# Matrix multiplication followed by rotary position embedding over twelve heads

A Trainium2 kernel in Tile, and a series of changes to it. Each change is traced through the code, then its result is given.

The kernel runs 64 tiles of 128 rows in 16 groups of four, transposing `x` in fp16 on `pe` or `dve` and multiplying it by the fp16 weight into six PSUM banks; the last group also uses the two transpose banks. `rope` has `dve` multiply each bank range by cosine and signed sine into product buffers in `tq`, the spent raw weight or, for the last unit, an `xs` buffer, and `pool` (or `dve` near the end) adds the two products into one of five `ov` buffers. DMA stores on `act` and `sp` send `ov` columns to the output. Ordering between engines comes from `Flow`: `do` looks up the string keys in `reads` and `writes`, waits on the semaphore counts filed under them, and leaves out waits that `settle` finds already implied.

## The reference

~~~python
import numpy as np
def setup_inputs():
    batch, seq, hidden, n_heads = (16, 512, 768, 12)
    head_dim = hidden // n_heads
    return {'x': np.random.randn(batch, seq, hidden).astype(np.float32), 'weight': np.random.randn(hidden, hidden).astype(np.float32), 'cos': np.random.randn(seq, head_dim).astype(np.float32), 'sin': np.random.randn(seq, head_dim).astype(np.float32), 'n_heads': n_heads}
def reference(x: np.ndarray, weight: np.ndarray, cos: np.ndarray, sin: np.ndarray, n_heads: int) -> np.ndarray:
    batch, seq, hidden = x.shape
    head_dim = hidden // n_heads
    y = np.matmul(x, weight)
    y = y.reshape(batch, seq, n_heads, head_dim)
    y1, y2 = (y[..., :head_dim // 2].copy(), y[..., head_dim // 2:].copy())
    cos_exp = cos[np.newaxis, :, np.newaxis, :].copy()
    sin_exp = sin[np.newaxis, :, np.newaxis, :].copy()
    cos1, cos2 = (cos_exp[..., :head_dim // 2].copy(), cos_exp[..., head_dim // 2:].copy())
    sin1, sin2 = (sin_exp[..., :head_dim // 2].copy(), sin_exp[..., head_dim // 2:].copy())
    out1 = y1 * cos1 - y2 * sin1
    out2 = y2 * cos2 + y1 * sin2
    out = np.concatenate([out1, out2], axis=-1)
    return out.reshape(batch, seq, hidden).astype(np.float32)
import numpy as _np_drawn
_drawn = setup_inputs
def setup_inputs():
    _np_drawn.random.seed(54217700)
    return _drawn()
~~~

## The kernel

This version passes the check below.

~~~python
from contextlib import ExitStack
import numpy as np
import concourse.bass as bass
import concourse.tile as tile
from concourse import mybir
from concourse.bass import ds, ts
from concourse._compat import with_exitstack
FP32 = mybir.dt.float32
FP16 = mybir.dt.float16
MULT = mybir.AluOpType.mult
ADD = mybir.AluOpType.add
class Flow:
    def __init__(self, nc, tc):
        self.nc, self.tc = nc, tc
        self.eng = {
            "pe": nc.tensor, "dve": nc.vector, "act": nc.scalar,
            "pool": nc.gpsimd, "sp": nc.sync,
        }
        self.sems, self.count, self.known, self.order = {}, {}, {}, {}
        self.wrote, self.readby = {}, {}
        self.seen = {e: {} for e in self.eng}
    def sem(self, name):
        if name not in self.sems:
            self.sems[name] = self.tc.alloc_semaphore("f_" + name)
            self.count[name] = 0
        return self.sems[name]
    def do(self, e, make, reads=(), writes=(), dma=None, tick=True, after=0):
        need = {}
        for k in reads:
            for s, v in self.wrote.get(k, {}).items():
                need[s] = max(need.get(s, 0), v)
        for k in writes:
            for d in (self.wrote, self.readby):
                for s, v in d.get(k, {}).items():
                    need[s] = max(need.get(s, 0), v)
        if e == "pe":
            need.pop("pe", None)
            if after:
                need["pe"] = after
        waits = self.settle(e, need)
        for s, v in waits[:-1]:
            self.eng[e].wait_ge(self.sem(s), v)
        i = make(self.eng[e])
        if waits:
            s, v = waits[-1]
            i.wait_op(self.sem(s), v, "sem-ge")
        name, step = (dma, 16) if dma else (e, 1)
        self.sem(name)
        self.order[name] = len(self.order) + sum(self.count.values())
        at = self.count[name] + step
        if tick or dma:
            i.then_inc(self.sems[name], step)
            self.count[name] = at
            self.known[name, at] = dict(self.seen[e])
        for k in reads:
            d = self.readby.setdefault(k, {})
            d[name] = max(d.get(name, 0), at)
        for k in writes:
            self.wrote[k] = {name: at}
            self.readby[k] = {}
        return i
    def settle(self, e, need):
        seen = self.seen[e]
        left = [(s, v) for s, v in need.items() if seen.get(s, 0) < v]
        out = []
        for s, v in left:
            if any(
                (t, u) != (s, v) and self.known.get((t, u), {}).get(s, 0) >= v
                for t, u in left
            ):
                continue
            out.append((s, v))
        for s, v in left:
            seen[s] = max(seen.get(s, 0), v)
            for t, u in self.known.get((s, v), {}).items():
                seen[t] = max(seen.get(t, 0), u)
        return out
    def finish(self, e, keys):
        need = {}
        for k in keys:
            for d in (self.wrote, self.readby):
                for s, v in d.get(k, {}).items():
                    need[s] = max(need.get(s, 0), v)
        for s, v in sorted(self.settle(e, need), key=lambda q: self.order[q[0]]):
            self.eng[e].wait_ge(self.sem(s), v)
@with_exitstack
def kernel_body(
    ctx: ExitStack,
    tc: tile.TileContext,
    x: bass.AP,
    weight: bass.AP,
    cos: bass.AP,
    sin: bass.AP,
    n_heads: int,
    out: bass.AP,
):
    ctx.enter_context(tc.tile_critical(no_gpsimd_drain=True))
    nc = tc.nc
    f = Flow(nc, tc)
    do = f.do
    P = nc.NUM_PARTITIONS
    B, S, H = x.shape
    NH = int(n_heads)
    D = H // NH
    HD = D // 2
    R = 32
    NQ = P // R
    NT = H // (2 * P)
    SB = S // P
    QB = 4
    NG = B * SB // QB
    NTILE = QB * NG
    CHUNKS = [(t, e) for t in range(NT) for e in range(2)]
    LAST = NG - 1
    BLOCKS = {}
    for g in range(5, 15):
        BLOCKS[g, 1] = "pool" if g % 2 == 0 and g >= 4 else "sp"
    def sbuf(name, shape, dt):
        return nc.alloc_sbuf_tensor(name, shape, dt).ap()
    NX, NB, NBH, NC, NCP, NXT, NXP, NOV = 10, 3, 3, 5, 2, 8, 4, 5
    ident = sbuf("ident", [P, P], FP16)
    csn = sbuf("csn", [P, 2, SB, D], FP32)
    w_raw = sbuf("w_raw", [P, NT, 2, H], FP32)
    w_sb = sbuf("w_sb", [P, NT, 2, H], FP16)
    xs_b = [sbuf(f"xs{i}", [P, H], FP32) for i in range(NX)]
    xb_b = [sbuf(f"xb{i}", [P, 2 * H], FP32) for i in range(NB)]
    xh_b = [sbuf(f"xh{i}", [P, 2 * H], FP16) for i in range(NBH)]
    xc_b = [sbuf(f"xc{i}", [P, H], FP16) for i in range(NC)]
    xd_b = [sbuf(f"xd{i}", [P, 2 * H], FP16) for i in range(NCP)]
    xt_b = [sbuf(f"xt{i}", [P, NT, 2, P], FP16) for i in range(NXT)]
    xp_b = [sbuf(f"xp{i}", [P, 2 * H], FP16) for i in range(NXP)]
    tq_mem = sbuf("tq", [P, 6144], FP32)
    cold = tq_mem[:, 0:256].bitcast(FP16)
    sin_sb = tq_mem[:, 6144 - SB * D : 6144].rearrange("p (r d) -> p r d", d=D)
    w_flat = w_raw.rearrange("p t e n -> p (t e n)")
    W_HOME = [f"wr{t}{h}" for t, h in CHUNKS]
    def products(at, n, lo, hi):
        mem, base, name = (tq_mem, at, "tq") if at < 6144 else (w_flat, at - 6144, "tw")
        keys = {f"{name}{c // 256}" for j in range(2)
                for c in range(base + j * n + lo, base + j * n + hi, 256)}
        v = mem[:, base : base + 2 * n].rearrange("p (j n) -> p j n", j=2)
        return v[:, :, lo:hi], sorted(keys)
    HOMES0, HOMES, HOMESL = (0, 1024, 3072, 4096), (6144, 0, 3072), (0, 1024, 2048, 3072, 4096, 5120)
    ov_b = [sbuf(f"ov{i}", [P, QB * H], FP32) for i in range(NOV)]
    py = nc.alloc_psum_tensor("py", [P, 6 * 512], FP32).ap()
    pt2 = nc.alloc_psum_tensor("pt", [P, 2, 512], FP32).ap()
    pt_b = [pt2[:, i] for i in range(2)]
    HP = P // 2
    def ring(name, n, state={}):
        k = state.get((id(f), name), 0)
        state[id(f), name] = k + 1
        return k % n
    def copy(e, o, i_):
        return lambda eng: (
            eng.copy(out=o, in_=i_) if e == "act" else eng.tensor_copy(out=o, in_=i_)
        )
    def where(i):
        g, s = divmod(i, QB)
        return QB * (g // SB) + s, g % SB
    def pair_of(i):
        return i // QB, (i % QB) // 2
    def is_block(i):
        return pair_of(i) in BLOCKS
    xs, xc, xT = {}, {}, {}
    def load(i, e="sp"):
        b, r = where(i)
        k = ring("xs", NX)
        xs[i] = k
        do(e, lambda eng: eng.dma_start(
            out=xs_b[k], in_=x[b].rearrange("(p r) h -> r p h", r=SB)[r]),
            writes=[f"xs{k}"], dma=f"xs{k}")
    def load_quarter(gh, q):
        g, h = gh
        b, r = where(g * QB + 2 * h)
        e = BLOCKS[gh]
        src = x[b : b + 2].rearrange("b (j a r) (q k) -> r q a (b j) k", r=SB, a=R, q=NQ)
        if q == 0:
            xs[gh] = ring("xh", NBH) if e == "pool" else ring("xb", NB)
        k = xs[gh]
        name = f"xh{k}" if e == "pool" else f"xb{k}"
        buf = xh_b[k] if e == "pool" else xb_b[k]
        dst = buf.rearrange("p (j k) -> p j k", j=2 * NQ)
        do(e, lambda eng: eng.dma_start(out=dst[ts(q, R)], in_=src[r, q]),
           writes=[f"{name}q{q}"], dma=name)
    wv = weight.rearrange("(p t e) n -> t e p n", t=NT, e=2)
    def load_w(c, e="sp"):
        t, h = c
        do(e, lambda eng: eng.dma_start(out=w_raw[:, t, h], in_=wv[t, h]),
           writes=[f"wr{t}{h}"], dma=f"w{t}{h}")
    def cast_w(c, e):
        t, h = c
        do(e, copy(e, w_sb[:, t, h], w_raw[:, t, h]),
           reads=[f"wr{t}{h}"], writes=[f"w{t}{h}"])
    def cast(i, e):
        k = xs[i]
        c = ring("xc", NC)
        xc[i] = c
        do(e, copy(e, xc_b[c].rearrange("p (t m e) -> p t m e", t=NT, e=2),
                   xs_b[k].rearrange("p (m t e) -> p t m e", t=NT, e=2)),
           reads=[f"xs{k}"], writes=[f"xc{c}"])
    def turn(i, e):
        c = xc[i]
        k = ring("pt", 2)
        z = ring("xt", NXT)
        src = xc_b[c].rearrange("p (t m e) -> p t e m", t=NT, e=2)
        pt = pt_b[k].bitcast(FP16)[:, 0:H].rearrange("p (t e m) -> p t e m", t=NT, e=2)
        for t, h in CHUNKS:
            do("pe", lambda eng: eng.transpose(pt[:, t, h, :], src[:, t, h, :], ident),
               reads=[f"xc{c}", "ident"], writes=[f"pt{k}"], tick=(t, h) == CHUNKS[-1])
        do(e, copy(e, xt_b[z], pt), reads=[f"pt{k}"], writes=[f"xt{z}"])
        xT[i] = (lambda t, h: xt_b[z][:, t, h, :], f"xt{z}")
    def turn_rows(i, e):
        c = xc[i]
        z = ring("xt", NXT)
        src = xc_b[c].rearrange("p (t m e) -> p t e m", t=NT, e=2)
        pts = [pt_b[r].bitcast(FP16)[:, 0 : H // 2].rearrange(
            "p (t e m) -> p t e m", t=NT, e=2) for r in range(2)]
        for t, h in CHUNKS:
            for r in range(2):
                rows = ts(r, HP)
                do("pe", lambda eng: eng.transpose(
                    pts[r][:, t, h, :], src[rows, t, h, :], ident[rows, rows]),
                    reads=[f"xc{c}", "ident"], writes=[f"pt{r}"], tick=(t, h) == CHUNKS[-1])
        do(e, copy(e, xt_b[z].rearrange("p t e (r m) -> p r (t e) m", r=2),
                   pt2.bitcast(FP16)[:, :, 0 : H // 2].rearrange("p r (c m) -> p r c m", m=HP)),
           reads=["pt0", "pt1"], writes=[f"xt{z}"])
        xT[i] = (lambda t, h: xt_b[z][:, t, h, :], f"xt{z}")
    def cast_pair(gh, e="act"):
        k = xs[gh]
        c = ring("xd", NCP)
        xc[gh] = c
        do(e, copy(e, xd_b[c].rearrange("p (t j e) -> p t j e", t=NT, e=2),
                   xb_b[k].rearrange("p (j t e) -> p t j e", t=NT, e=2)),
           reads=[f"xb{k}q{q}" for q in range(NQ)], writes=[f"xd{c}"])
    def turn_pair(gh):
        g, h = gh
        z = ring("xp", NXP)
        dst = xp_b[z].bitcast(FP32)
        if BLOCKS[gh] == "pool":
            k = xs[gh]
            src = xh_b[k].bitcast(FP32).rearrange("p (j t) -> p t j", t=NT)
            rd = [f"xh{k}q{q}" for q in range(NQ)]
        else:
            c = xc[gh]
            src, rd = xd_b[c].bitcast(FP32), [f"xd{c}"]
        v = xp_b[z].rearrange("p (t m e) -> p t e m", t=NT, e=2)
        do("dve", lambda eng: eng.transpose(out=dst, in_=src), reads=rd, writes=[f"xp{z}"])
        for s in (0, 1):
            xT[g * QB + 2 * h + s] = (
                lambda t, e, s=s: v[:, t, e, ts(s, P)], f"xp{z}")
    def units(g):
        if g < LAST:
            cut = [2560] if g == LAST - 1 else []
            at = [0, 512, 1536, 2048] + cut + [3072]
            return [(c, z, py[:, c:z], [f"ps{b}" for b in range(c // 512, z // 512)],
                     "dve" if (g, c) == (LAST - 1, 2560) else "pool")
                    for c, z in zip(at, at[1:])]
        u = [(c, c + 512, py[:, c : c + 512], [f"ps{c // 512}"], "pool")
             for c in range(0, 2048, 512)]
        if g == LAST:
            for k, (home, bank) in enumerate([
                (py[:, 2048:2304], "ps4"), (py[:, 2560:2816], "ps5"),
                (pt_b[0][:, 0:256], "pt0"), (pt_b[1][:, 0:256], "pt1"),
            ]):
                c = 2048 + 256 * k
                u.append((c, c + 256, home, [bank], "pool" if k < 3 else "dve"))
        return u
    def pieces(g, s):
        out_, lo = [], s * H
        for c0, c1, ps, banks, _ in units(g):
            step = 512 if len(banks) > 1 else c1 - c0
            for k, b in enumerate(banks):
                a, z = max(lo, c0 + k * step), min(lo + H, c0 + (k + 1) * step)
                if a < z:
                    out_.append((a, z, ps[:, a - c0 : z - c0], b))
        return out_
    def mm_piece(i, piece, c, start, stop, tick):
        g, s = divmod(i, QB)
        a, z, ps, bank = piece
        get, key = xT[i]
        t, h = c
        do("pe", lambda eng: eng.matmul(
            ps, get(t, h), w_sb[:, t, h, a - s * H : z - s * H], start=start, stop=stop),
            reads=[key, f"w{t}{h}"], writes=[bank], tick=tick)
    LAG = 1024
    closed = {}
    def walk(pair, r):
        g, h = divmod(pair, 2)
        for bank in ((0, 1, 2) if r == 0 else (2, 0, 1)):
            opens = (r == 0) == (bank < 2)
            lo = h * 1536 + bank * 512
            parts = [(lo, lo + 512)] if bank != 1 else [(lo, lo + 256), (lo + 256, lo + 512)]
            for a, z in parts:
                i = g * QB + a // H
                for c in CHUNKS:
                    yield z - a, (g, i, a, z, r, c, opens,
                                  opens and (a, c) == (lo, CHUNKS[0]),
                                  c == CHUNKS[-1], z == lo + 512)
    def one(g, i, a, z, r, c, opens, start, ends, whole):
        s, rows, (t, h), bank = i % QB, ts(r, HP), c, a // 512
        get, key = xT[i]
        after = closed[g, bank] if not opens and c == CHUNKS[0] else 0
        do("pe", lambda eng: eng.matmul(
            py[:, a:z], get(t, h)[rows], w_sb[rows, t, h, a - s * H : z - s * H],
            start=start, stop=not opens and ends and whole, skip_group_check=True),
            reads=[key, f"w{t}{h}"], writes=[f"ps{bank}"], tick=ends, after=after)
        if ends and whole and opens:
            closed[g, bank] = f.count["pe"]
        if ends and whole and not opens:
            ready.setdefault(g, set()).add(bank)
    ready, roped = {}, set()
    lines = [[], []]
    at = [0, LAG]
    def both(upto):
        while True:
            n = [(at[r], r) for r in (0, 1) if lines[r]]
            if not n or min(n)[0] >= upto:
                return
            r = min(n)[1]
            cols, what = lines[r].pop(0)
            at[r] += cols
            one(*what)
            g = what[0]
            for u in units(g):
                k = g, u[0]
                if k not in roped and {b for b in range(u[0] // 512, u[1] // 512)} <= ready.get(g, set()):
                    roped.add(k)
                    rope(g, u)
    ov_of = {}
    late, between, tq_of = [], [], [0]
    def rope(g, u):
        c0, c1, ps, banks, adder = u
        w, r = c1 - c0, g % SB
        nh = w // D
        whole = 0 < g < LAST - 1 and (g, c0 // 1536) != (LAST - 2, 1)
        if adder == "dve" and g == LAST:
            k = len(late)
            tq, keys = xs_b[k][:, 0 : 2 * w].rearrange("p (j n) -> p j n", j=2), [f"xs{k}"]
        elif 0 < g < LAST:
            lo = c0 % 1536
            if lo == 0:
                tq_of[0] = HOMES[ring("tq", len(HOMES))]
            tq, keys = products(tq_of[0], 1536, lo, lo + w)
            if tq_of[0] >= 6144:
                keys = keys + W_HOME
        else:
            homes = HOMESL if g else HOMES0
            tq, keys = products(homes[ring(f"tq{g}", len(homes))], w, 0, w)
        do("dve", lambda eng: eng.tensor_tensor(
            out=tq.rearrange("p j (h d) -> p j h d", d=D),
            in0=ps.rearrange("p (h d) -> p h d", d=D)
            .unsqueeze(1).broadcast_to((P, 2, nh, D)),
            in1=csn[:, :, r, :].unsqueeze(2).broadcast_to((P, 2, nh, D)),
            op=MULT), reads=banks + ["csn"], writes=keys)
        if g not in ov_of:
            ov_of[g] = ring("ov", NOV)
        o = ov_of[g]
        if whole:
            if c0 % 1536 == 0:
                return
            c0, w = c0 - 512, 1536
            tq, keys = products(tq_of[0], 1536, 0, 1536)
        def add():
            do(adder, lambda eng: eng.tensor_tensor(
                out=ov_b[o][:, ds(c0, w)].rearrange("p (h t d) -> p h t d", t=2, d=HD),
                in0=tq[:, 0].rearrange("p (h t d) -> p h t d", t=2, d=HD),
                in1=tq[:, 1].rearrange("p (h t d) -> p h t d", t=2, d=HD)[:, :, ::-1, :],
                op=ADD), reads=[q for q in keys if q not in W_HOME], writes=[f"ov{o}c{c}" for c in range(c0, c1, 64)])
        if adder == "dve":
            (late if g == LAST else between).append(add)
        else:
            add()
        if g == LAST and c0 == 0:
            for more in between:
                more()
    def store(g, c0, c1, e):
        o = ov_of[g]
        b, r = where(g * QB)
        s0, s1 = c0 // H, -(-c1 // H)
        dst = out.rearrange("b (p r) h -> r p b h", r=SB)[r, :, b + s0 : b + s1]
        src = ov_b[o].rearrange("p (b h) -> p b h", b=QB)[:, s0:s1]
        if (c1 - c0) % H:
            dst = dst[:, 0, c0 - s0 * H : c1 - s0 * H]
            src = src[:, 0, c0 - s0 * H : c1 - s0 * H]
        do(e, lambda eng: eng.dma_start(out=dst, in_=src),
           reads=[f"ov{o}c{c}" for c in range(c0, c1, 64)], dma=f"ov{o}_{c0}")
    do("dve", lambda eng: eng.memset(cold, 0.0), writes=["tq0"])
    do("pool", lambda eng: eng.memset(ident, 0.0), writes=["ident"])
    do("pool", lambda eng: eng.affine_select(
        out=ident, in_=ident, compare_op=mybir.AluOpType.not_equal, fill=1.0,
        base=0, pattern=[[-1, P]], channel_multiplier=1), writes=["ident"])
    order = [0, 1, "w0", 2, "w1", "w2", 3, "w3", "w4", "w5"]
    for k in order:
        if isinstance(k, int):
            load(k)
        else:
            load_w(CHUNKS[int(k[1])])
    do("sp", lambda eng: eng.dma_start(
        out=csn[:, 0], in_=cos.rearrange("(p r) d -> p r d", r=SB)), writes=["cos"], dma="cos")
    do("sp", lambda eng: eng.dma_start(
        out=sin_sb, in_=sin.rearrange("(p r) d -> p r d", r=SB)), writes=["tq23"], dma="sin")
    fetch, quarters = [], []
    soon = [p for p in sorted(BLOCKS) if BLOCKS[p] == "sp"]
    for i in range(QB, NTILE):
        if soon and i >= max(2, soon[0][0] - 1) * QB:
            quarters += [(soon[0], q) for q in (0, 2, 1, 3)]
            soon.pop(0)
        if not is_block(i):
            fetch.append(i)
            if quarters:
                fetch.append(quarters.pop(0))
        elif quarters and quarters[0][0] == pair_of(i):
            fetch.append(quarters.pop(0))
    fetched = [0]
    xs_used, xb_used = [0], [0]
    xs_sent, xb_sent = [4], [0]
    def pump():
        while fetched[0] < len(fetch):
            j = fetch[fetched[0]]
            if isinstance(j, int):
                if xs_sent[0] - xs_used[0] >= NX:
                    return
                load(j)
                xs_sent[0] += 1
            else:
                if j[1] == 0:
                    if xb_sent[0] - xb_used[0] >= NB:
                        return
                    xb_sent[0] += 1
                load_quarter(*j)
            fetched[0] += 1
    WARM = 12
    warmed = [0]
    def warm(k):
        for _ in range(k):
            b = warmed[0] % 6
            do("pe", lambda eng: eng.matmul(
                py[:, ts(b, 512)], cold[:, 0:P], cold, start=True, stop=warmed[0] < WARM - 6),
                reads=["tq0"], writes=[f"ps{b}"], tick=False)
            warmed[0] += 1
    def mm0(i, c):
        last = c == CHUNKS[-1]
        ps = pieces(0, i)
        for p in ps:
            a, z, _, bank = p
            stop = last and (z % 512 == 0)
            mm_piece(i, p, c, False, stop, tick=last or p is ps[-1])
    def castx(i, e):
        cast(i, e)
        xs_used[0] += 1
    U0 = units(0)
    warm(9)
    castx(0, "act")
    turn(0, "dve")
    castx(1, "act")
    warm(3)
    turn(1, "dve")
    castx(2, "act")
    cast_w(CHUNKS[0], "dve")
    for i in (0, 1):
        mm0(i, CHUNKS[0])
    turn(2, "act")
    castx(3, "act")
    for c in CHUNKS[1:3]:
        cast_w(c, "dve")
        for i in (0, 1):
            mm0(i, c)
    for c in CHUNKS[:2]:
        mm0(2, c)
    turn(3, "act")
    mm0(2, CHUNKS[2])
    for c in CHUNKS[3:5]:
        cast_w(c, "dve")
        for i in (0, 1, 2):
            mm0(i, c)
    cast_w(CHUNKS[5], "dve")
    do("dve", lambda eng: eng.tensor_copy(
        out=csn[:, 1, :, 0:HD], in_=sin_sb[:, :, HD:D]), reads=["tq23"], writes=["csn1"])
    do("dve", lambda eng: eng.tensor_scalar_mul(
        out=csn[:, 1, :, HD:D], in0=sin_sb[:, :, 0:HD], scalar1=-1.0),
        reads=["tq23", "csn1", "cos"], writes=["csn"])
    assert not quarters
    pump()
    rows_on = [False]
    state = {"cast": 4, "turn": 4, "bturn": 0, "pool": 0}
    pairs = sorted(BLOCKS)
    pool_pairs = [p for p in pairs if BLOCKS[p] == "pool"]
    def casts(upto, most=NTILE):
        while state["cast"] < min(upto, NTILE) and most > 0:
            most -= 1
            i = state["cast"]
            state["cast"] += 1
            if not is_block(i):
                castx(i, "act")
            elif i % 2 == 0 and BLOCKS[pair_of(i)] == "sp":
                cast_pair(pair_of(i))
                xb_used[0] += 1
            pump()
    def turns(upto, most=NTILE):
        while state["turn"] < min(upto, NTILE) and most > 0:
            i = state["turn"]
            state["turn"] += 1
            if not is_block(i):
                most -= 1
                (turn_rows if rows_on[0] else turn)(i, "act")
    def bturns(upto):
        while state["bturn"] < len(pairs):
            gh = pairs[state["bturn"]]
            if gh[0] * QB + 2 * gh[1] >= upto:
                return
            turn_pair(gh)
            state["bturn"] += 1
    def pool_loads(upto):
        while state["pool"] < len(pool_pairs):
            gh = pool_pairs[state["pool"]]
            if gh[0] * QB + 2 * gh[1] >= upto:
                return
            for q in (0, 2, 1, 3):
                load_quarter(gh, q)
            state["pool"] += 1
    stores = {}
    for g in range(LAST):
        for s in range(QB) if g < LAST - 5 else (0, 2):
            if g < LAST - 5:
                i, n = 3 * QB + QB * g + s, 1
            elif g < LAST - 1:
                i, n = QB * (LAST - 3) + 3 + 2 * (g - LAST + 5) + s // 2, 2
            else:
                i, n = QB * (g + 1) + s, 2
            stores.setdefault(i, []).append(
                (g, s * H, (s + n) * H, "act" if g < LAST - 2 else "sp"))
    C_AHEAD, T_AHEAD, B_AHEAD, P_AHEAD = 5, 3, 4, 20
    ROWS = QB * LAST - 2
    for i in (0, 1):
        mm0(i, CHUNKS[5])
    rope(0, U0[0])
    rope(0, U0[1])
    mm0(2, CHUNKS[5])
    rope(0, U0[2])
    casts(6)
    for c in CHUNKS[:3]:
        mm0(3, c)
    turns(5)
    for c in CHUNKS[3:5]:
        mm0(3, c)
    turns(6)
    mm0(3, CHUNKS[5])
    rope(0, U0[3])
    casts(8)
    for i in range(QB, NTILE):
        g, s = divmod(i, QB)
        us = units(g)
        done_to = (s + 1) * H
        rows_on[0] = QB <= i <= QB * LAST
        if i < ROWS:
            if s % 2 == 0:
                for r in range(2):
                    lines[r].extend(walk(i // 2, r))
            for n in range(1, 4):
                both((i - QB) * 4608 + n * 1536)
                if n == (1 if i > QB else 2):
                    turns(i + T_AHEAD, 1)
        if i == ROWS:
            both(NTILE * 4608)
        for n, p in enumerate(pieces(g, s)) if i >= ROWS else ():
            a, z, _, bank = p
            if n == 1 and i < QB * LAST:
                turns(i + T_AHEAD, 1)
            for c in CHUNKS:
                mm_piece(i, p, c, c == CHUNKS[0], c == CHUNKS[-1],
                         tick=c == CHUNKS[-1])
            for u in us:
                if u[1] == z:
                    rope(g, u)
        bturns(i + B_AHEAD)
        turns(i + 1 + (T_AHEAD if i > QB else 2), 1)
        for q in stores.get(i, ()):
            store(*q)
        casts(i + 1 + (C_AHEAD if i > QB else 4), 1 + i % 2)
        pool_loads(i + P_AHEAD)
        if g == LAST:
            if s == 2:
                store(g, 0, H, "sp")
            if s == 3:
                store(g, H, 2 * H, "act")
    nc.gpsimd.drain()
    store(LAST, 2 * H, 2048, "sp")
    store(LAST, 2048, 3 * H, "act")
    store(LAST, 3 * H, 3 * H + 256, "sp")
    store(LAST, 3 * H + 256, 3 * H + 512, "act")
    for add in late:
        add()
    store(LAST, 3 * H + 512, 4 * H, "sp")
    f.finish("act", [f"ov{o}c{c}" for o in range(NOV) for c in range(0, QB * H, 64)])
_INS = ['x', 'weight', 'cos', 'sin', 'n_heads']
_OUTS = [((16, 512, 768), 'float32')]
_NUMBERS = {'n_heads': 12}
def kernel(**inputs):
    import numpy as _np
    import concourse.bacc as _bacc
    import concourse.tile as _tile
    from concourse import mybir as _mybir
    from concourse.bass_utils import run_bass_kernel_spmd as _run
    nc = _bacc.Bacc("TRN2", target_bir_lowering=False, num_devices=1)
    arrays, args = {}, []
    for name in _INS:
        if name in _NUMBERS:
            args.append(_NUMBERS[name])
            continue
        a = _np.ascontiguousarray(inputs[name])
        if a.dtype.kind in "iu":
            a = a.astype(_np.int64)
        arrays[f"in_{name}_dram"] = a
        args.append(nc.dram_tensor(f"in_{name}_dram", a.shape, _mybir.dt.from_np(a.dtype), kind="ExternalInput").ap())
    for i, (shape, dtype) in enumerate(_OUTS):
        dt = _mybir.dt.from_np(_np.dtype(dtype))
        args.append(nc.dram_tensor(f"out_{i}_dram", shape, dt, kind="ExternalOutput").ap())
    with _tile.TileContext(nc) as tc:
        kernel_body(tc, *args)
    r = _run(nc, [arrays], core_ids=[0])
    got = tuple(r.results[0][f"out_{i}_dram"] for i in range(len(_OUTS)))
    return got[0]
~~~

## The check

Each version is built for the chip and then run in the instruction-level simulator with its race detector on. The run must end, and the outputs must be finite and agree with the reference within bounds. A version can fail by a data race (a PSUM bank conflict among them), a semaphore race, a deadlock, NaN or inf, wrong values, a read of memory that it has not written, or a refusal by the build. The simulator fills memory that was never written with NaN and refuses most reads of bytes that still belong to an earlier tile. Tile gives a tile its slot at its first write; tiles of one tag take their slots in the order in which the code first writes them, while other ready work may be reordered; a deadlock over slots is found when the kernel is built.

## Change 1, to the kernel above

~~~diff
--- before.py
+++ after.py
@@ -16,7 +16,7 @@
             "pe": nc.tensor, "dve": nc.vector, "act": nc.scalar,
             "pool": nc.gpsimd, "sp": nc.sync,
         }
-        self.sems, self.count, self.known, self.order = {}, {}, {}, {}
+        self.sems, self.count, self.known = {}, {}, {}
         self.wrote, self.readby = {}, {}
         self.seen = {e: {} for e in self.eng}
     def sem(self, name):
@@ -46,7 +46,6 @@
             i.wait_op(self.sem(s), v, "sem-ge")
         name, step = (dma, 16) if dma else (e, 1)
         self.sem(name)
-        self.order[name] = len(self.order) + sum(self.count.values())
         at = self.count[name] + step
         if tick or dma:
             i.then_inc(self.sems[name], step)
@@ -81,7 +80,7 @@
             for d in (self.wrote, self.readby):
                 for s, v in d.get(k, {}).items():
                     need[s] = max(need.get(s, 0), v)
-        for s, v in sorted(self.settle(e, need), key=lambda q: self.order[q[0]]):
+        for s, v in self.settle(e, need):
             self.eng[e].wait_ge(self.sem(s), v)
 @with_exitstack
 def kernel_body(
@@ -263,7 +262,7 @@
                 (pt_b[0][:, 0:256], "pt0"), (pt_b[1][:, 0:256], "pt1"),
             ]):
                 c = 2048 + 256 * k
-                u.append((c, c + 256, home, [bank], "pool" if k < 3 else "dve"))
+                u.append((c, c + 256, home, [bank], "pool" if k < 1 else "dve"))
         return u
     def pieces(g, s):
         out_, lo = [], s * H
@@ -367,12 +366,9 @@
                 in1=tq[:, 1].rearrange("p (h t d) -> p h t d", t=2, d=HD)[:, :, ::-1, :],
                 op=ADD), reads=[q for q in keys if q not in W_HOME], writes=[f"ov{o}c{c}" for c in range(c0, c1, 64)])
         if adder == "dve":
-            (late if g == LAST else between).append(add)
+            late.append(add)
         else:
             add()
-        if g == LAST and c0 == 0:
-            for more in between:
-                more()
     def store(g, c0, c1, e):
         o = ov_of[g]
         b, r = where(g * QB)
@@ -436,7 +432,7 @@
             b = warmed[0] % 6
             do("pe", lambda eng: eng.matmul(
                 py[:, ts(b, 512)], cold[:, 0:P], cold, start=True, stop=warmed[0] < WARM - 6),
-                reads=["tq0"], writes=[f"ps{b}"], tick=False)
+                reads=["cold"], writes=[f"ps{b}"], tick=False)
             warmed[0] += 1
     def mm0(i, c):
         last = c == CHUNKS[-1]
@@ -591,7 +587,7 @@
     for add in late:
         add()
     store(LAST, 3 * H + 512, 4 * H, "sp")
-    f.finish("act", [f"ov{o}c{c}" for o in range(NOV) for c in range(0, QB * H, 64)])
+    f.finish("sp", [f"ov{o}c{c}" for o in range(NOV) for c in range(0, QB * H, 64)])
 _INS = ['x', 'weight', 'cos', 'sin', 'n_heads']
 _OUTS = [((16, 512, 768), 'float32')]
 _NUMBERS = {'n_heads': 12}
~~~

The change drops the wait ordering in `finish` and moves it to `sp`, gives more closing adds to `dve` through one `late` list, and has the `warm` matmuls read key `cold`. Two things are to be checked: whether the `warm` matmuls wait for the memset of `cold`, and whether every store of `ov` columns is issued after the `late` add that writes them.

`do("dve", lambda eng: eng.memset(cold, 0.0), writes=["tq0"])` files its count under `tq0`, so `self.wrote["tq0"]` is `dve` at 1. The key `cold` stands in no `writes` list. With `reads=["cold"]` the lookup `self.wrote.get(k, {})` is empty, `ps0` has no earlier user, and `need` stays empty. `warm(9)` is the first work on `pe`, so no earlier wait there covers `dve` either. The Trainium skill's "Trainium Architecture — The Big Picture" says engines run in parallel and synchronize only through semaphores. The matmuls therefore read the `tq` bytes that the memset writes with no order between them: a data race. It matters, since `mm0` passes `False` as `start` and group 0 adds onto the warm products.

The unit (14, 2560) belongs to `dve` and now sits in `late`, which runs after the loop. `store` of group 14's columns 1536 to 3072 is issued at `i` = 62, and group 15's stores of 2304 and 2560 also precede `for add in late:`. All three send old columns. The unordered warm read comes first, at the program's start.

Verdict: it fails with a data race.

Result: the version failed with a data race.

~~~text
RaceCondition: Single-core race (core 0)
WRITE(tq) without proper synchronization with prior op READ(tq) which is PE instruction #2, but this WRITE is only synchronized with PE instructions through #0.
Prior Instruction I-75 :  PE Matmult out=[dt.float32@py_set+512:[[3072, 128], [1, 512]]] in=[dt.float16@tq_set:[[12288, 128], [1, 512]], dt.float16@tq_set:[[12288, 128], [1, 128]]] start_tensor_calc=True stop_tensor_calc=True tile_size=(128, 128) tile_position=(0, 0) 
Current Instruction I-57 : DVE Memset out=[dt.uint32@tq_set:[[6144, 128], [1, 256]]] mode=Const constant=0  update:S[f_dve]++1
~~~

## Change 2, to the kernel above

~~~diff
--- before.py
+++ after.py
@@ -140,6 +140,7 @@
                 for c in range(base + j * n + lo, base + j * n + hi, 256)}
         v = mem[:, base : base + 2 * n].rearrange("p (j n) -> p j n", j=2)
         return v[:, :, lo:hi], sorted(keys)
+    ident32 = w_flat[:, 3072 : 3072 + P]
     HOMES0, HOMES, HOMESL = (0, 1024, 3072, 4096), (6144, 0, 3072), (0, 1024, 2048, 3072, 4096, 5120)
     ov_b = [sbuf(f"ov{i}", [P, QB * H], FP32) for i in range(NOV)]
     py = nc.alloc_psum_tensor("py", [P, 6 * 512], FP32).ap()
@@ -253,17 +254,13 @@
             cut = [2560] if g == LAST - 1 else []
             at = [0, 512, 1536, 2048] + cut + [3072]
             return [(c, z, py[:, c:z], [f"ps{b}" for b in range(c // 512, z // 512)],
-                     "dve" if (g, c) == (LAST - 1, 2560) else "pool")
+                     {(LAST - 1, 1536): "dve", (LAST - 1, 2048): "hold"}.get((g, c), "pool"))
                     for c, z in zip(at, at[1:])]
-        u = [(c, c + 512, py[:, c : c + 512], [f"ps{c // 512}"], "pool")
-             for c in range(0, 2048, 512)]
-        if g == LAST:
-            for k, (home, bank) in enumerate([
-                (py[:, 2048:2304], "ps4"), (py[:, 2560:2816], "ps5"),
-                (pt_b[0][:, 0:256], "pt0"), (pt_b[1][:, 0:256], "pt1"),
-            ]):
-                c = 2048 + 256 * k
-                u.append((c, c + 256, home, [bank], "pool" if k < 3 else "dve"))
+        u = [(c, c + 512, py[:, c : c + 512], [f"ps{c // 512}"], "pool") for c in (0, 512)]
+        for k, e in enumerate(("hold", "pool", "hold", "pool", "pool", "pe", "pool", "dve")):
+            b, c = (k + 2) % 8, 1024 + 256 * k
+            home = pt_b[b - 6] if 6 <= b else py[:, ts(b, 512)]
+            u.append((c, c + 256, home[:, 0:256], [f"pt{b - 6}" if 6 <= b else f"ps{b}"], e))
         return u
     def pieces(g, s):
         out_, lo = [], s * H
@@ -327,11 +324,14 @@
                     roped.add(k)
                     rope(g, u)
     ov_of = {}
-    late, between, tq_of = [], [], [0]
+    late, after_all, between, tq_of, held = [], [], [], [0], []
     def rope(g, u):
         c0, c1, ps, banks, adder = u
         w, r = c1 - c0, g % SB
         nh = w // D
+        if g == LAST and c0 == 0:
+            for more in between:
+                more()
         whole = 0 < g < LAST - 1 and (g, c0 // 1536) != (LAST - 2, 1)
         if adder == "dve" and g == LAST:
             k = len(late)
@@ -343,9 +343,14 @@
             tq, keys = products(tq_of[0], 1536, lo, lo + w)
             if tq_of[0] >= 6144:
                 keys = keys + W_HOME
+        elif held:
+            tq, keys = products(held[0], 512, 256, 512)
         else:
             homes = HOMESL if g else HOMES0
-            tq, keys = products(homes[ring(f"tq{g}", len(homes))], w, 0, w)
+            home = homes[ring(f"tq{g}", len(homes))]
+            if adder == "hold":
+                held.append(home)
+            tq, keys = products(home, 512, 0, 256) if adder == "hold" else products(home, w, 0, w)
         do("dve", lambda eng: eng.tensor_tensor(
             out=tq.rearrange("p j (h d) -> p j h d", d=D),
             in0=ps.rearrange("p (h d) -> p h d", d=D)
@@ -360,19 +365,34 @@
                 return
             c0, w = c0 - 512, 1536
             tq, keys = products(tq_of[0], 1536, 0, 1536)
+        if adder == "hold":
+            return
+        if (g, c0) == (LAST - 1, 2560):
+            c0, w = 2048, 1024
+            tq, keys = products(tq_of[0], 1536, 512, 1536)
+        if held and g == LAST:
+            c0, w = c0 - 256, 512
+            tq, keys = products(held.pop(), 512, 0, 512)
         def add():
             do(adder, lambda eng: eng.tensor_tensor(
                 out=ov_b[o][:, ds(c0, w)].rearrange("p (h t d) -> p h t d", t=2, d=HD),
                 in0=tq[:, 0].rearrange("p (h t d) -> p h t d", t=2, d=HD),
                 in1=tq[:, 1].rearrange("p (h t d) -> p h t d", t=2, d=HD)[:, :, ::-1, :],
                 op=ADD), reads=[q for q in keys if q not in W_HOME], writes=[f"ov{o}c{c}" for c in range(c0, c1, 64)])
-        if adder == "dve":
+        def add_pe():
+            halves = tq[:, 0], tq[:, 1].rearrange("p (h t d) -> p h t d", t=2, d=HD)[:, :, ::-1, :]
+            ps = py[:, 1024 : 1024 + w]
+            for j in range(2):
+                do("pe", lambda eng: eng.matmul(ps, ident32, halves[j], start=j == 0, stop=j == 1),
+                   reads=keys + ["ident32"], writes=["ps2"], tick=j == 1)
+            do("act", copy("act", ov_b[o][:, ds(c0, w)], ps), reads=["ps2"],
+               writes=[f"ov{o}c{c}" for c in range(c0, c1, 64)])
+        if adder == "pe":
+            after_all.append(add_pe)
+        elif adder == "dve":
             (late if g == LAST else between).append(add)
         else:
             add()
-        if g == LAST and c0 == 0:
-            for more in between:
-                more()
     def store(g, c0, c1, e):
         o = ov_of[g]
         b, r = where(g * QB)
@@ -383,7 +403,7 @@
             dst = dst[:, 0, c0 - s0 * H : c1 - s0 * H]
             src = src[:, 0, c0 - s0 * H : c1 - s0 * H]
         do(e, lambda eng: eng.dma_start(out=dst, in_=src),
-           reads=[f"ov{o}c{c}" for c in range(c0, c1, 64)], dma=f"ov{o}_{c0}")
+           reads=[f"ov{o}c{c}" for c in range(c0, c1, 64)], dma=f"ov{o}_{c0 // (2 * H)}")
     do("dve", lambda eng: eng.memset(cold, 0.0), writes=["tq0"])
     do("pool", lambda eng: eng.memset(ident, 0.0), writes=["ident"])
     do("pool", lambda eng: eng.affine_select(
@@ -573,6 +593,9 @@
                 if u[1] == z:
                     rope(g, u)
         bturns(i + B_AHEAD)
+        if i == 2 * QB:
+            do("pool", lambda eng: eng.tensor_copy(out=ident32, in_=ident),
+               reads=["ident"], writes=["ident32", "wr20"])
         turns(i + 1 + (T_AHEAD if i > QB else 2), 1)
         for q in stores.get(i, ()):
             store(*q)
@@ -586,11 +609,10 @@
     nc.gpsimd.drain()
     store(LAST, 2 * H, 2048, "sp")
     store(LAST, 2048, 3 * H, "act")
-    store(LAST, 3 * H, 3 * H + 256, "sp")
-    store(LAST, 3 * H + 256, 3 * H + 512, "act")
-    for add in late:
+    for add in after_all + late:
         add()
-    store(LAST, 3 * H + 512, 4 * H, "sp")
+    store(LAST, 3 * H, 3 * H + 256, "act")
+    store(LAST, 3 * H + 256, 4 * H, "sp")
     f.finish("act", [f"ov{o}c{c}" for o in range(NOV) for c in range(0, QB * H, 64)])
 _INS = ['x', 'weight', 'cos', 'sin', 'n_heads']
 _OUTS = [((16, 512, 768), 'float32')]
~~~

The change re-cuts the last groups' units, does one closing add on `pe` through `ident32`, and names store semaphores by output half. Two things are to be checked: whether waits on an `ov{o}_` semaphore shared by several stores prove the intended store finished, and whether `add_pe` sums both `tq` halves into `ps2` in the right column order with `ident32` intact.

For `g < LAST - 5` the schedule issues four one-tile stores, with `c0` 0, 768, 1536 and 2304, and `c0 // (2 * H)` gives 1 for the last two. On `ov3`, group 3 takes `ov3_1` to 32; group 8's stores of 1536 and 2304 take it to 48 and 64. They are issued on `act` at `i` = 46 and 47, and the second waits for nothing of the first.

Group 8's add is `whole`, spans both of group 3's stores and waits for 32, the full count then. Group 13's second half is not `whole`: of group 8's two stores there, its `pool` add of 1536 to 2048 follows only the reader of those columns, and so waits for `ov3_1` at 48. The Trainium skill's "DMA: Bandwidth & Descriptors" says up to 16 engines each add one, and that two DMAs in flight on one semaphore can fill each other's count. So 48 does not prove the 1536 store finished: a semaphore race.

`add_pe` is sound: `start` at `j == 0`, `stop` at `j == 1`, swapped halves as in `add`, and `ident32` at 3072 lies beyond the products home of `w_flat`, 0 to 3072.

Verdict: it fails with a semaphore race.

Result: the version failed with a semaphore race.

~~~text
SemaphoreRace: Pool (I-2186) waits for semaphore $135 f_ov3_1 >= 48, which can be met by Activation (I-1885) (incremented it to 48) and also by Activation (I-1914) (incremented it to 64): on hardware the wait may pass after either.
~~~

## Change 3, to the kernel above

~~~diff
--- before.py
+++ after.py
@@ -46,7 +46,6 @@
             i.wait_op(self.sem(s), v, "sem-ge")
         name, step = (dma, 16) if dma else (e, 1)
         self.sem(name)
-        self.order[name] = len(self.order) + sum(self.count.values())
         at = self.count[name] + step
         if tick or dma:
             i.then_inc(self.sems[name], step)
@@ -81,7 +80,7 @@
             for d in (self.wrote, self.readby):
                 for s, v in d.get(k, {}).items():
                     need[s] = max(need.get(s, 0), v)
-        for s, v in sorted(self.settle(e, need), key=lambda q: self.order[q[0]]):
+        for s, v in self.settle(e, need):
             self.eng[e].wait_ge(self.sem(s), v)
 @with_exitstack
 def kernel_body(
~~~

The change stops recording `self.order` and lets `finish` issue its closing waits in the order in which `settle` returns them. Two things are to be checked: whether the waits on `act` still cover the final count of every outstanding `ov` store semaphore whatever their order, and whether nothing left in `Flow` or `kernel_body` depends on entries of `self.order`.

`finish` walks 240 keys, five buffers of 48 column blocks, and takes the largest count per semaphore from `self.wrote` and `self.readby`. For `ov1` to `ov4` the last users are groups 11 to 14 with two half stores each, filed at 48 on `ov{o}_0` and `ov{o}_1536`. For `ov0`, group 15's seven stores are filed at their final counts, 64 for `c0` 0 and 1536, 48 for 768 and 2304, 16 for 2048, 2560 and 2816. Older counts on a buffer were awaited by the adds that overwrote it.

`settle` decides what to drop by testing each entry against all of `left`, and the sort was applied to its result, so the set of waits is the same. Semaphores here only rise through `then_inc`, and `act` passes the sequence only when every `wait_ge` is met, in any order.

`self.order` was filled in `do` and read in the sort key; both are gone and only the empty dict remains. `self.sem(name)` still creates the semaphore before `then_inc`. The list `order` in `kernel_body` is a separate local that drives the first loads.

Verdict: it passes the check.

Result: the version passed the check.

## Change 4, on top of change 3

~~~diff
--- before.py
+++ after.py
@@ -16,7 +16,7 @@
             "pe": nc.tensor, "dve": nc.vector, "act": nc.scalar,
             "pool": nc.gpsimd, "sp": nc.sync,
         }
-        self.sems, self.count, self.known, self.order = {}, {}, {}, {}
+        self.sems, self.count, self.known = {}, {}, {}
         self.wrote, self.readby = {}, {}
         self.seen = {e: {} for e in self.eng}
     def sem(self, name):
@@ -112,7 +112,7 @@
     CHUNKS = [(t, e) for t in range(NT) for e in range(2)]
     LAST = NG - 1
     BLOCKS = {}
-    for g in range(5, 15):
+    for g in range(4, 14):
         BLOCKS[g, 1] = "pool" if g % 2 == 0 and g >= 4 else "sp"
     def sbuf(name, shape, dt):
         return nc.alloc_sbuf_tensor(name, shape, dt).ap()
@@ -139,6 +139,7 @@
                 for c in range(base + j * n + lo, base + j * n + hi, 256)}
         v = mem[:, base : base + 2 * n].rearrange("p (j n) -> p j n", j=2)
         return v[:, :, lo:hi], sorted(keys)
+    ident32 = w_flat[:, 3072 : 3072 + P]
     HOMES0, HOMES, HOMESL = (0, 1024, 3072, 4096), (6144, 0, 3072), (0, 1024, 2048, 3072, 4096, 5120)
     ov_b = [sbuf(f"ov{i}", [P, QB * H], FP32) for i in range(NOV)]
     py = nc.alloc_psum_tensor("py", [P, 6 * 512], FP32).ap()
@@ -252,17 +253,13 @@
             cut = [2560] if g == LAST - 1 else []
             at = [0, 512, 1536, 2048] + cut + [3072]
             return [(c, z, py[:, c:z], [f"ps{b}" for b in range(c // 512, z // 512)],
-                     "dve" if (g, c) == (LAST - 1, 2560) else "pool")
+                     {(LAST - 1, 1536): "dve", (LAST - 1, 2048): "hold"}.get((g, c), "pool"))
                     for c, z in zip(at, at[1:])]
-        u = [(c, c + 512, py[:, c : c + 512], [f"ps{c // 512}"], "pool")
-             for c in range(0, 2048, 512)]
-        if g == LAST:
-            for k, (home, bank) in enumerate([
-                (py[:, 2048:2304], "ps4"), (py[:, 2560:2816], "ps5"),
-                (pt_b[0][:, 0:256], "pt0"), (pt_b[1][:, 0:256], "pt1"),
-            ]):
-                c = 2048 + 256 * k
-                u.append((c, c + 256, home, [bank], "pool" if k < 3 else "dve"))
+        u = [(c, c + 512, py[:, c : c + 512], [f"ps{c // 512}"], "pool") for c in (0, 512)]
+        for k, e in enumerate(("hold", "pool", "hold", "pool", "pool", "pe", "pool", "dve")):
+            b, c = (k + 2) % 8, 1024 + 256 * k
+            home = pt_b[b - 6] if 6 <= b else py[:, ts(b, 512)]
+            u.append((c, c + 256, home[:, 0:256], [f"pt{b - 6}" if 6 <= b else f"ps{b}"], e))
         return u
     def pieces(g, s):
         out_, lo = [], s * H
@@ -326,11 +323,14 @@
                     roped.add(k)
                     rope(g, u)
     ov_of = {}
-    late, between, tq_of = [], [], [0]
+    late, after_all, between, tq_of, held = [], [], [], [0], []
     def rope(g, u):
         c0, c1, ps, banks, adder = u
         w, r = c1 - c0, g % SB
         nh = w // D
+        if g == LAST and c0 == 0:
+            for more in between:
+                more()
         whole = 0 < g < LAST - 1 and (g, c0 // 1536) != (LAST - 2, 1)
         if adder == "dve" and g == LAST:
             k = len(late)
@@ -342,9 +342,14 @@
             tq, keys = products(tq_of[0], 1536, lo, lo + w)
             if tq_of[0] >= 6144:
                 keys = keys + W_HOME
+        elif held:
+            tq, keys = products(held[0], 512, 256, 512)
         else:
             homes = HOMESL if g else HOMES0
-            tq, keys = products(homes[ring(f"tq{g}", len(homes))], w, 0, w)
+            home = homes[ring(f"tq{g}", len(homes))]
+            if adder == "hold":
+                held.append(home)
+            tq, keys = products(home, 512, 0, 256) if adder == "hold" else products(home, w, 0, w)
         do("dve", lambda eng: eng.tensor_tensor(
             out=tq.rearrange("p j (h d) -> p j h d", d=D),
             in0=ps.rearrange("p (h d) -> p h d", d=D)
@@ -359,19 +364,34 @@
                 return
             c0, w = c0 - 512, 1536
             tq, keys = products(tq_of[0], 1536, 0, 1536)
+        if adder == "hold":
+            return
+        if (g, c0) == (LAST - 1, 2560):
+            c0, w = 2048, 1024
+            tq, keys = products(tq_of[0], 1536, 512, 1536)
+        if held and g == LAST:
+            c0, w = c0 - 256, 512
+            tq, keys = products(held.pop(), 512, 0, 512)
         def add():
             do(adder, lambda eng: eng.tensor_tensor(
                 out=ov_b[o][:, ds(c0, w)].rearrange("p (h t d) -> p h t d", t=2, d=HD),
                 in0=tq[:, 0].rearrange("p (h t d) -> p h t d", t=2, d=HD),
                 in1=tq[:, 1].rearrange("p (h t d) -> p h t d", t=2, d=HD)[:, :, ::-1, :],
                 op=ADD), reads=[q for q in keys if q not in W_HOME], writes=[f"ov{o}c{c}" for c in range(c0, c1, 64)])
-        if adder == "dve":
+        def add_pe():
+            halves = tq[:, 0], tq[:, 1].rearrange("p (h t d) -> p h t d", t=2, d=HD)[:, :, ::-1, :]
+            ps = py[:, 1024 : 1024 + w]
+            for j in range(2):
+                do("pe", lambda eng: eng.matmul(ps, ident32, halves[j], start=j == 0, stop=j == 1),
+                   reads=keys + ["ident32"], writes=["ps2"], tick=j == 1)
+            do("act", copy("act", ov_b[o][:, ds(c0, w)], ps), reads=["ps2"],
+               writes=[f"ov{o}c{c}" for c in range(c0, c1, 64)])
+        if adder == "pe":
+            after_all.append(add_pe)
+        elif adder == "dve":
             (late if g == LAST else between).append(add)
         else:
             add()
-        if g == LAST and c0 == 0:
-            for more in between:
-                more()
     def store(g, c0, c1, e):
         o = ov_of[g]
         b, r = where(g * QB)
@@ -573,10 +593,10 @@
                     rope(g, u)
         bturns(i + B_AHEAD)
         turns(i + 1 + (T_AHEAD if i > QB else 2), 1)
+        casts(i + 1 + (C_AHEAD if i > QB else 4), 1 + i % 2)
+        pool_loads(i + P_AHEAD)
         for q in stores.get(i, ()):
             store(*q)
-        casts(i + 1 + (C_AHEAD if i > QB else 4), 1 + i % 2)
-        pool_loads(i + P_AHEAD)
         if g == LAST:
             if s == 2:
                 store(g, 0, H, "sp")
@@ -585,12 +605,11 @@
     nc.gpsimd.drain()
     store(LAST, 2 * H, 2048, "sp")
     store(LAST, 2048, 3 * H, "act")
-    store(LAST, 3 * H, 3 * H + 256, "sp")
-    store(LAST, 3 * H + 256, 3 * H + 512, "act")
-    for add in late:
+    for k, add in enumerate(late):
+        c = 3 * H + 256 * k
         add()
-    store(LAST, 3 * H + 512, 4 * H, "sp")
-    f.finish("act", [f"ov{o}c{c}" for o in range(NOV) for c in range(0, QB * H, 64)])
+        store(LAST, c, c + 256, "act" if k == 1 else "sp")
+    f.finish("sp", [f"ov{o}c{c}" for o in range(NOV) for c in range(0, QB * H, 64)])
 _INS = ['x', 'weight', 'cos', 'sin', 'n_heads']
 _OUTS = [((16, 512, 768), 'float32')]
 _NUMBERS = {'n_heads': 12}
~~~

The change shifts `BLOCKS` one group earlier, re-cuts the last groups' units with held and `pe` adds, reorders stores after casts, and rewrites the closing loop over `late`. Two things are to be checked: whether the closing code adds and stores every column of group `LAST`, including the add in `after_all`, and whether `ident32` is written before any matmul that reads it.

Group `LAST` now ends in four 256-column units: 2048 on `pool`, 2304 on `pe`, 2560 on `pool`, 2816 on `dve`. `rope` appends the `pe` add to `after_all` and the `dve` add to `late`, so `late` holds one entry; group 14's `dve` add goes to `between`.

`for k, add in enumerate(late):` therefore makes one trip. It adds 2816 to 3072, then with `k` = 0 stores 2304 to 2560. The stores before it cover 0 to 2304. Columns 2560 to 3072 are computed in `ov0` but go to no store: 512 columns on 128 partitions, batch 15's columns 256 to 767 at rows 4p + 3. That output memory is never written, and the simulator fills such memory with NaN. A second fault is finite: the loop walks `late` alone, so `add_pe` is not called, and 2304 to 2560 leaves with the values group 10 put in `ov0`.

`ident32` views `w_flat[:, 3072 : 3072 + P]`, raw weights of chunk (2, 0), not an identity. Its reader is `add_pe`, so with that uncalled no matmul reads it. The output still contains NaN.

Verdict: it produces NaN or inf.

Result: the version produced NaN or inf.

~~~text
output 0 (16, 512, 768): relative error nan (under 2e-2 is asked for); farthest at (15, 3, 256): nan for -0.1419816017150879; 65536 of 6291456 elements are not finite
~~~
